# A change to a kernel

A Trainium2 kernel in raw Bass. Each change is traced through the code before it is run; then its result is given, and at the end why.

## The inputs

From the reference program:

~~~python
D_MODEL = 2048
BATCH = 1
SEQ = 256
DEPTH = 2
CHUNK = 64
N_EVEN = (DEPTH + 1) // 2
N_ODD = DEPTH // 2
A_HEADS = 8
A_DK = 128
A_DV = 128
A_WIDTH = A_HEADS * A_DV
B_GROUPS = 8
B_GROUP_DIM = 128
B_WIDTH = B_GROUPS * B_GROUP_DIM
SGU_BLOCK = 128
AB_IN = 4 * A_WIDTH + 2 * B_WIDTH
AB_MIX = A_WIDTH + B_WIDTH
C_HEADS = 32
C_KV_HEADS = 4
C_GROUP = C_HEADS // C_KV_HEADS
HEAD_DIM = 64
WINDOW = 128
WINDOW_CHUNKS = WINDOW // CHUNK
KW = WINDOW_CHUNKS * CHUNK
QKV_DIM = (C_HEADS + 2 * C_KV_HEADS) * HEAD_DIM
ATTN_SCALE = HEAD_DIM ** -0.5
NUM_BUCKETS = 32
MAX_DISTANCE = 128
D_FF = -(-8 * D_MODEL // (3 * 256)) * 256
EPS = 1e-6
kernel_name = "hybrid_hgrn2_sgu_swa_sink_trunk"
_drawn_inputs = setup_inputs
def setup_inputs(seed: int = 0) -> dict:
    key = jax.random.key(seed)
    ks = jax.random.split(key, 17)
    f32 = jnp.float32
    nrm = lambda k, shape, s: jax.random.normal(k, shape, f32) * s
    return {
        "x": nrm(ks[0], (BATCH, SEQ, D_MODEL), 1.0),
        "mix_norm": 1.0 + nrm(ks[1], (DEPTH, D_MODEL), 0.02),
        "ffn_norm": 1.0 + nrm(ks[2], (DEPTH, D_MODEL), 0.02),
        "final_norm": 1.0 + nrm(ks[3], (D_MODEL,), 0.02),
        "w_ab_in": nrm(ks[4], (N_EVEN, D_MODEL, AB_IN), D_MODEL ** -0.5),
        "a_lb_raw": nrm(ks[5], (N_EVEN, A_HEADS * A_DK), 1.0),
        "a_out_norm": 1.0 + nrm(ks[6], (N_EVEN, A_WIDTH), 0.02),
        "b_v_norm": 1.0 + nrm(ks[7], (N_EVEN, B_WIDTH), 0.02),
        "b_spatial_w": nrm(ks[8], (N_EVEN, B_GROUPS, SGU_BLOCK, SGU_BLOCK), SGU_BLOCK ** -0.5),
        "b_spatial_b": 1.0 + nrm(ks[9], (N_EVEN, B_GROUPS, SGU_BLOCK), 0.1),
        "w_ab_out": nrm(ks[10], (N_EVEN, AB_MIX, D_MODEL), AB_MIX ** -0.5),
        "w_qkv": nrm(ks[11], (N_ODD, D_MODEL, QKV_DIM), D_MODEL ** -0.5),
        "c_sinks": nrm(ks[12], (N_ODD, C_HEADS), 0.5),
        "w_c_out": nrm(ks[13], (N_ODD, C_HEADS * HEAD_DIM, D_MODEL), (C_HEADS * HEAD_DIM) ** -0.5),
        "rel_bias": nrm(ks[14], (NUM_BUCKETS, C_HEADS), 0.5),
        "w_ffn_in": nrm(ks[15], (DEPTH, D_MODEL, 2 * D_FF), D_MODEL ** -0.5),
        "w_ffn_out": nrm(ks[16], (DEPTH, D_FF, D_MODEL), D_FF ** -0.5),
    }
def setup_inputs(seed=0):
    import zlib
    import numpy as np
    out = dict(_drawn_inputs(seed))
    spreads = {}
    factors = {'mix_norm': 2.891,
     'ffn_norm': 8.621,
     'final_norm': 25.416,
     'a_out_norm': 18.354,
     'b_v_norm': 22.985,
     'c_sinks': 179.03,
     'b_spatial_b': 3.789,
     'rel_bias': 8.0}
    for name, (base, spread) in spreads.items():
        noise = np.random.default_rng([zlib.crc32(name.encode()), seed]).standard_normal(out[name].shape)
        drawn = base * np.exp(spread * noise) if base else spread * noise
        out[name] = __import__('jax').numpy.asarray(drawn.astype(out[name].dtype))
    for name, factor in factors.items():
        out[name] = (out[name] * factor).astype(out[name].dtype)
    return out
~~~

## The kernel

This version passes the check below. Parts that the changes do not touch are left out, as marked.

~~~python
import itertools
from contextlib import ExitStack
import concourse.bass as bass
import numpy as np
from concourse import mybir
F32 = mybir.dt.float32
F32R = mybir.dt.float32r
I32 = mybir.dt.int32
ALU = mybir.AluOpType
ACT = mybir.ActivationFunctionType
AX = mybir.AxisListType
P = 128
D = 2048
T = 256
NT = T // P
KT = D // P
W = 512
GROUPS = D // W
HEADS = 8
CHUNK = 64
D_FF = 5632
FB = D_FF // W
# ... lines 23 to 31 left out
C_KV = 4
# ... lines 33 to 37 left out
RING = 8
# ... lines 39 to 41 left out
R_ABO = R_AB + AB_ROUNDS
# ... lines 43 to 46 left out
R_CO = R_QKV + QKV_ROUNDS
R_F1 = R_CO + GROUPS
AB_COLS = [1024, 1536, 0, 512, 2048, 2560, 5120, 5632, 4096, 4608, 3072, 3584]
F_R, Q_R, I_R, V_R, U_R, GATE_R = range(0, 12, 2)
# ... lines 51 to 62 stand in the diff
def shape_constants():
    s = np.arange(P)[:, None]
    t = np.arange(P)[None, :]
    mats = [s == t, (s <= t) & (s // CHUNK == t // CHUNK)]
# ... lines 67 to 73 left out
def trunk(nc, x_in, final_norm, w_ab_in, a_lb_raw, b_v_norm, w_ab_out, w_qkv, c_sinks, w_c_out,
          rel_bias, w_ffn_in, w_ffn_out, cols_in, spatial_in, consts_in, onehot_in, out):
    ctx = ExitStack()
    with ctx:
        place = [-(-nc.sbuf_base // LINE) * LINE]
        def sb(name, shape, dt=F32, at=None):
            size = -(-4 * int(np.prod(shape[1:])) // 32) * 32
            if at is None:
                at = place[0]
                place[0] += size
            return nc.alloc_sbuf_tensor_at(name, shape, dt, offset=at)
        def sem(name):
            return ctx.enter_context(nc.semaphore(name))
        raw_at = place[0]
        raw = sb("raw", [P, RAWS, 2 * W])
        hi_at = place[0]
        w_hi = sb("w_hi", [P, RING, 2 * W], F32R)
        lo_at = place[0]
        w_lo = sb("w_lo", [P, RING, 2 * W], F32R)
        x = sb("x", [P, NT, D])
        xT_hi = sb("xT_hi", [P, KT, T], F32R)
        xT_lo = sb("xT_lo", [P, KT, T], F32R)
        KB = 1024
# ... lines 97 to 103 stand in the diff
        ones = sb("ones", [P, 8])
        ssq = sb("ssq", [P, 5, NT, GROUPS])
        rms = sb("rms", [P, 5, NT])
# ... lines 107 to 122 left out
        bias = sb("bias", [P, C_KV, 2, 2, P], at=bias_at)
        bvn = sb("bvn", [P, 1024], at=bias_at)
# ... lines 125 to 129 left out
        mixT_hi = sb("mixT_hi", [P, KT, T], F32R, at=at_mix)
        mixT_lo = sb("mixT_lo", [P, KT, T], F32R, at=at_mix + 16 * KB)
# ... lines 132 to 135 left out
        swT = sb("swT", [P, HEADS, P], at=bias_at + 4 * KB)
# ... lines 137 to 140 left out
        mixB_hi = sb("mixB_hi", [P, HEADS, T], F32R, at=bias_at)
        mixB_lo = sb("mixB_lo", [P, HEADS, T], F32R, at=r1 + 20 * KB)
        o_sq = sb("o_sq", [P, NT, 1024], at=at_mix + 8 * KB)
# ... lines 144 to 169 stand in the diff
        qT_c = sb("qT_c", [P, 2, 4, 4, CHUNK], at=r1 + 8 * KB)
        k_c = sb("k_c", [P, NT, C_KV, 2, HD], at=r1 + 16 * KB)
        kT_c = sb("kT_c", [P, C_KV, T], at=r1 + 20 * KB)
# ... lines 173 to 176 left out
        rel_dram = nc.dram_tensor("rel_dram", [C_HEADS, CHUNK, 192], F32, kind="Internal").ap()
        hid_dram = nc.dram_tensor("hid_dram", [P, 4, 8 * 32], F32, kind="Internal").ap()
        x_dram = [nc.dram_tensor(f"x{i}_dram", [P, 4, 8 * 32], F32, kind="Internal").ap() for i in range(2)]
        ps = ctx.enter_context(nc.psum_tensor("ps", [P, 8, W], F32))
        PAIR = [ps[:, 2 * i:2 * i + 2, :] for i in range(4)]
        SIDE = [PAIR[2], PAIR[3]]
        flat = [pair.rearrange("p b n -> p (b n)") for pair in PAIR]
# ... lines 184 to 186 left out
        hi_ready, lo_ready, chunk_used = sem("hi_ready"), sem("lo_ready"), sem("chunk_used")
# ... lines 188 to 212 left out
        mh_ready, mixT_ready = sem("mh_ready"), sem("mixT_ready")
        silu_ready, hid_ready = sem("silu_ready"), sem("hid_ready")
        ht_done, hh_ready, hT_ready = sem("ht_done"), sem("hh_ready"), sem("hT_ready")
# ... lines 216 to 222 stand in the diff
        s_step, s_hi_ready, s_ready = sem("s_step"), sem("s_hi_ready"), sem("s_ready")
        y_copied, y_landed = sem("y_copied"), [sem("y0_landed"), sem("y1_landed")]
        qkv_read = sem("qkv_read")
# ... lines 226 to 236 left out
        def _(sp):
# ... lines 238 to 241 left out
            def load(r, s, view, k0, col):
                if not (isinstance(r, int) and r == 0 and s < RAWS):
                    sp.wait_ge(lo_ready, r * RING + (s + 1 - RAWS))
                sp.dma_start(raw[:, s % RAWS, :].rearrange("p (k n) -> p k n", k=2),
                             view[:, bass.ds(k0, 2), bass.ds(col, W)]).then_inc(landed[s % RAWS], 16)
            def load_round(r, view, col, first=0):
                for s in range(first, RING):
                    load(r, s, view, 2 * s, col)
            def load_output(base, view, order):
                for c, (n, k0) in enumerate(order):
                    load(base + c // RING, c % RING, view, k0, n * W)
            xv = x_in[0].rearrange("(t p) d -> p t d", p=P)
            def load_x(g):
                sp.dma_start(x[:, :, g * W:(g + 1) * W], xv[:, :, g * W:(g + 1) * W]).then_inc(x_in_s[g + 1], 16)
            load(0, 0, ab_w, 0, AB_COLS[0])
            for b in range(2):
                sp.dma_start(x[:, :, b * T:(b + 1) * T], xv[:, :, b * T:(b + 1) * T]).then_inc(x_in_s[b], 16)
# ... lines 259 to 268 left out
            def load_ffn(layer, base):
                w1 = w_ffn_in[layer].rearrange("(k p) n -> p k n", p=P)
                w2 = w_ffn_out[layer].rearrange("(k p) n -> p k n", p=P)
                def down(r, f):
# ... lines 273 to 279 stand in the diff
                            parts.append((dst[:, half:4:2, :], w1[:, 2 * GROUPS_UP[g][1]:2 * GROUPS_UP[g][1] + 2, bass.ds(f * W + half * D_FF, W)]))
                        else:
# ... lines 282 to 293 stand in the diff
                    for g in range(BLOCK_GROUPS):
                        load_group(f, g, f == 1)
# ... lines 296 to 302 stand in the diff
                sp.wait_ge(group_used, group_at(0, FB - 1) + BLOCK_GROUPS)
                for j in range(first, last):
                    for h2 in range(2):
                        for pp in range(2):
                            head = 8 * j + 2 * pp + h2
                            src = bass.AP(tensor=rel_dram.tensor,
                                          offset=rel_dram.offset + head * CHUNK * 192 + CHUNK - 1,
                                          ap=[[191, CHUNK], [4 * CHUNK * 192, 2], [1, P]])
                            sp.dma_start(bias[pp * CHUNK:(pp + 1) * CHUNK, j, h2, :, :], src).then_inc(bias_in, 16)
# ... lines 312 to 319 left out
            for t in range(NT):
                for n, (g, ready) in enumerate(((3, y_dve), (0, y_act), (2, y_dve), (1, y_act))):
                    sp.wait_ge(ready, 2 * t + n // 2 + 1)
                    sp.dma_start(ov[:, t, g * W:(g + 1) * W], x[:, t, g * W:(g + 1) * W]).then_inc(stored, 16)
            sp.wait_ge(stored, 16 * GROUPS * NT)
        @block.gpsimd
        def _(pool):
# ... lines 327 to 329 left out
            def carry_out(f, layer):
                pool.wait_ge(hid_turned, f + (layer * (FB - 1) + 1))
                pool.dma_start(hid_dram, hid_blk[:, :, :, :, :].rearrange("p j k t b -> p j (k t b)")).then_inc(hid_out, 16)
            def carry_in(f, layer):
# ... lines 334 to 336 left out
                for j in range(4):
                    src = bass.AP(tensor=hid_dram.tensor, offset=hid_dram.offset + j * 256,
                                  ap=[[1024, 32], [32 * 1024, 4], [1, 256]])
                    pool.dma_start(hid_rows[32 * j:32 * (j + 1), :, :, :, :].rearrange("p i k t b -> p i (k t b)"),
                                   src).then_inc(hid_in, 16)
            def add_y(f, layer, n):
                pool.wait_ge(y_copied, (layer * BLOCKS + f) * GROUPS + n + 1)
                pool.dma_start(x[:, :, n * W:(n + 1) * W], y[n % 2][:, :, :],
                               accum_op=ALU.add).then_inc(y_landed[n % 2], 16)
            def carry_x(layer, n):
# ... lines 347 to 352 left out
                for j in range(4):
                    src = bass.AP(tensor=x_dram[i].tensor, offset=x_dram[i].offset + j * 256,
                                  ap=[[1024, 32], [32 * 1024, 4], [1, 256]])
                    pool.dma_start(x_rows[i][32 * j:32 * (j + 1), :, :, :, :].rearrange("p i k t b -> p i (k t b)"),
                                   src).then_inc(x_rows_in[i], 16)
# ... lines 358 to 372 left out
        def _(act):
            def hi(r, s):
                act.wait_ge(landed[s % RAWS], r * (16 * RING // RAWS) + 16 * (s // RAWS + 1))
                if not (isinstance(r, int) and r == 0):
                    act.wait_ge(chunk_used, r * RING + (s + 1 - RING))
                act.activation(w_hi[:, s, :], raw[:, s % RAWS, :], ACT.Copy).then_inc(hi_ready, 1)
            def his(r, first, last):
                for s in range(first, last):
                    hi(r, s)
# ... lines 382 to 437 left out
            def read_round(r, fn, dst, c0):
                act.wait_ge(chunk_used, RING * (r + 1))
# ... lines 440 to 499 left out
            def turned_his(item, hi_part, k0, scale):
                act.wait_ge(item_done, item + 1)
                for b in range(2):
                    for h in range(2):
                        k = k0 + 2 * b + h
                        ins = act.mul(hi_part[:, k, :], SIDE[item % 2][:, b, h * T:(h + 1) * T], scale(k))
# ... lines 506 to 542 left out
                xT_his(phase, 3, PAIR[pairs[3]])
                square_group(phase, 3)
            output_rounds(R_ABO, 1, ABO_PAIRS)
            def silu(f, layer, base):
                if isinstance(f, int) and f == 0:
                    act.wait_ge(chunk_used, RING * (base + 1))
                else:
                    act.wait_ge(out_step, f * 5 + (5 * (layer * BLOCKS - 1) + 4))
                for t in range(NT):
                    src = PAIR[0][:, t, :] if isinstance(f, int) and f == 0 else gu[:, t, :]
                    act.activation(hid[:, t, :], src, ACT.Silu,
                                   scale=rstd[:, 2 * layer + 1, t:t + 1]).then_inc(silu_ready, 1)
            def rows_hi(f, layer, hT_hi):
                act.wait_ge(hid_in, f * 64 + (layer * (FB - 1) + 1) * 64)
                act.copy(hT_hi[:, :, :].rearrange("p k (t i b) -> p (k t) i b", t=NT, i=4),
                         hid_rows[:, :, :, :, :].rearrange("p i k t b -> p (k t) i b")).then_inc(hh_ready, 2)
            def hT_his(f, layer, hT_hi):
                for b in range(2):
                    act.wait_ge(ht_done, 2 * layer + b + 1)
                    for h in range(2):
                        ins = act.copy(hT_hi[:, 2 * b + h, :], PAIR[2][:, b, h * T:(h + 1) * T])
# ... lines 564 to 585 stand in the diff
                act.wait_ge(group_used, f * BLOCK_GROUPS + (group_at(layer, 0) + LAST_STRASSEN + 1))
                act.wait_ge(hid_turned, f + layer * (FB - 1))
                act.copy(gu[:, 0, :], ps[:, 0, :]).then_inc(p1_copied, 1)
            def copy_y(f, layer, n):
                if isinstance(f, int) and f == 0:
                    if layer or n >= 2:
                        act.wait_ge(y_landed[n % 2], 16 * (layer * BLOCKS * 2 + n // 2))
                else:
                    act.wait_ge(y_landed[n % 2], f * 32 + 16 * (layer * BLOCKS * 2 + n // 2))
                act.wait_ge(group_used, f * BLOCK_GROUPS + (group_at(layer, 0) + BLOCK_GROUPS + N_UP + n + 1))
                act.copy(y[n % 2][:, :, :].rearrange("p t w -> p (t w)"), flat[n % 2]).then_inc(y_copied, 1)
            def ffn(layer, base):
                root(2 * layer + 1)
                act.wait_ge(rstd_ready, 2 * layer + 2)
                ahead(base + 1, 2)
                for n, i in enumerate((0, 2, 1, 3)):
                    act.wait_ge(s_step, 5 * layer + n + 2)
                    act.copy(s_hi[i][:, :, :], s_sum[:, i, :, :]).then_inc(s_hi_ready, 1)
                ahead(base + 1, 5)
                silu(0, layer, base)
                ahead(base + 1, 7)
                def block(f, first):
                    def hi_(g):
                        hi_group(f, layer, g, first, base)
                    before = 0 if isinstance(f, int) and f == 2 else f - 2
                    hi_(0)
# ... lines 612 to 614 left out
                    hi_(1)
                    if not first:
                        copy_y(before, layer, 2)
                    hi_(2)
                    if not first:
# ... lines 620 to 627 stand in the diff
                    hi_(11)
                    silu(f, layer, base)
                block(1, True)
                block(2, False)
                with act.Fori(3, FB - 1) as f:
                    block(f, False)
                block(FB - 1, False)
# ... lines 635 to 646 stand in the diff
            for g, (r, s, pair) in enumerate(((Q, 1, 0), (Q, 3, 1), (Q, 5, 2), (Q + 1, 0, 3))):
                ahead(r, s)
                xT_his(2, g, PAIR[pair])
# ... lines 650 to 652 left out
            def read_kv():
                act.wait_ge(chunk_used, RING * (R_QKV + 1))
# ... lines 655 to 663 left out
            def read_q(j):
                act.wait_ge(chunk_used, RING * (R_QKV + j + 2))
# ... lines 666 to 714 left out
            act.dma_start(fnorm[:, :], final_norm.rearrange("(a n) -> a n", a=1).broadcast_to([P, D])).then_inc(fnorm_in, 16)
# ... lines 716 to 733 left out
        def _(dve):
            def lo(r, s):
                dve.wait_ge(hi_ready, r * RING + (s + 1))
                dve.tensor_tensor(w_lo[:, s, :], raw[:, s % RAWS, :], w_hi[:, s, :], ALU.subtract).then_inc(lo_ready, 1)
            def los(r, first, last):
                for s in range(first, last):
                    lo(r, s)
# ... lines 741 to 778 left out
            def norm(phase):
                dve.wait_ge(squares, 2 * GROUPS * (phase + 1))
                dve.tensor_reduce(rms[:, phase, :], ssq[:, phase, :, :], AX.X, ALU.add).then_inc(f_chain, 1)
                f_count[0] += 1
                dve.wait_ge(f_chain, f_count[0])
                dve.tensor_scalar(rms[:, phase, :], rms[:, phase, :], 1.0 / D, EPS, ALU.mult, ALU.add).then_inc(mean_ready, 1)
# ... lines 785 to 827 left out
            for r in range(1, AB_ROUNDS):
# ... lines 829 to 855 left out
                if r == V_R + 2:
                    dve.wait_ge(v_squares, 1)
                    dve.tensor_scalar(v_rstd[:, :, :], v_sum[:, :, :], 1.0 / 1024, EPS, ALU.mult, ALU.add).then_inc(v_mean, 1)
# ... lines 859 to 901 left out
            dve.tensor_tensor(e1[:, :, 1, :], g1[:, :, 1, :],
                              g1[:, :, 0, CHUNK - 1:CHUNK].broadcast_to([P, HEADS, CHUNK]), ALU.add).then_inc(e_ready, 1)
# ... lines 904 to 908 left out
            for t in range(NT):
                dve.wait_ge(o_squares, t + 1)
                after(dve.tensor_reduce(o_sum[:, t, :], o_sq[:, t, :].rearrange("p (h d) -> p h d", h=HEADS), AX.X, ALU.add))
                dve.tensor_scalar(o_rstd[:, t, :], o_sum[:, t, :], 1.0 / P, EPS, ALU.mult, ALU.add).then_inc(o_mean, 1)
# ... lines 913 to 925 left out
            def add_group(n, banks):
                for t in range(NT):
                    ins = dve.tensor_tensor(x[:, t, n * W:(n + 1) * W], x[:, t, n * W:(n + 1) * W],
                                            banks[:, t, :], ALU.add)
                ins.then_inc(x_added, 1)
            def output_rounds(b, phase, pairs, order):
                ends = [max(c for c, (m, _) in enumerate(order) if m == n) for n in range(GROUPS)]
                def add(n):
                    dve.wait_ge(chunk_used, RING * b + ends[n] + 1)
# ... lines 935 to 937 left out
                add(0)
                turn_x_blocks(layer, 0)
                ahead(b + 2, 5)
                add(1)
# ... lines 942 to 946 left out
                add(2)
# ... lines 948 to 951 left out
                add(3)
# ... lines 953 to 955 left out
            def hidden(f, layer, base):
                fresh = isinstance(f, int) and f == 0
                if fresh:
                    dve.wait_ge(chunk_used, RING * (base + 2))
                else:
                    dve.wait_ge(out_step, f * 5 + 5 * layer * BLOCKS)
                for t in range(NT):
                    dve.wait_ge(silu_ready, f * 2 + (2 * FB * layer + t + 1))
                    dve.scalar_tensor_tensor(out=hid[:, t, :], in0=PAIR[1][:, t, :] if fresh else gu[:, 2 + t, :],
                                             scalar=rstd[:, 2 * layer + 1, t:t + 1], in1=hid[:, t, :],
                                             op0=ALU.mult, op1=ALU.mult).then_inc(hid_ready, 1)
            def turn_blocks(f, layer):
# ... lines 968 to 970 left out
                for t in range(NT):
                    ins = dve.transpose(hid_blk[:, :, :, t, :].rearrange("p j k b -> p k j b"), hid[:, t, :])
                ins.then_inc(hid_turned, 1)
            def rows_lo(f, layer, hT_hi, hT_lo):
                dve.wait_ge(hh_ready, f * 2 + (2 * FB * layer + 2))
                dve.tensor_tensor(hT_lo[:, :, :].rearrange("p k (t i b) -> p (k t) i b", t=NT, i=4),
                                  hid_rows[:, :, :, :, :].rearrange("p i k t b -> p (k t) i b"),
                                  hT_hi[:, :, :].rearrange("p k (t i b) -> p (k t) i b", t=NT, i=4),
                                  ALU.subtract).then_inc(hT_ready, 2)
            def hT_los(f, layer, hT_hi, hT_lo):
                for b in range(2):
                    dve.wait_ge(hh_ready, f * 2 + (2 * FB * layer + b + 1))
                    for h in range(2):
                        ins = dve.tensor_tensor(hT_lo[:, 2 * b + h, :], PAIR[2][:, b, h * T:(h + 1) * T],
                                                hT_hi[:, 2 * b + h, :], ALU.subtract)
                    ins.then_inc(hT_ready, 1)
# ... lines 987 to 994 stand in the diff
                a11, a21 = x_sum[:, :, 0, 0:P], x_sum[:, :, 0, P:T]
                a12, a22 = x_sum[:, :, 1, 0:P], x_sum[:, :, 1, P:T]
                dve.wait_ge(s_step, 5 * layer + 1)
                step(0, a21, a22, ALU.add)
                step(2, a21, a11, ALU.subtract)
                dve.wait_ge(s_step, 5 * layer + 2)
                step(1, s_sum[:, 0, :, :], a11, ALU.subtract)
                dve.wait_ge(s_step, 5 * layer + 4)
                step(3, a12, s_sum[:, 1, :, :], ALU.subtract)
            def sums_lo(layer):
# ... lines 1005 to 1023 stand in the diff
                ins = dve.tensor_tensor(lo_part[:, 0:4, :].rearrange("p s w -> p (s w)"),
                                        src[:, :, :].rearrange("p s w -> p (s w)"),
# ... lines 1026 to 1038 stand in the diff
                dve.wait_ge(p1_copied, f + layer * BLOCKS)
                dve.tensor_tensor(u_mid[:, :], ps[:, 1, :], gu[:, 0, :], ALU.add).then_inc(out_step, 1)
                dve.wait_ge(out_step, step + 1)
                dve.tensor_tensor(gu[:, 1:3, :], ps[:, 2:4, :], u_mid[:, :].rearrange("p (o w) -> p o w", o=1).broadcast_to([P, 2, W]),
                                  ALU.add).then_inc(out_step, 1)
                dve.wait_ge(out_step, step + 2)
                dve.tensor_tensor(gu[:, 3, :], ps[:, 3, :], gu[:, 1, :], ALU.add).then_inc(out_step, 1)
            def out_parts(f, layer):
                step = f * 5 + 5 * (layer * BLOCKS - 1)
                dve.wait_ge(group_used, f * BLOCK_GROUPS + (group_at(layer, 0) + N_UP))
                dve.wait_ge(out_step, step + 3)
                for i in range(2):
                    dve.tensor_tensor(gu[:, 2 * i:2 * i + 2, :], ps[:, 4 + 2 * i:6 + 2 * i, :], gu[:, 2 * i:2 * i + 2, :],
                                      ALU.add).then_inc(out_step, 1)
            def ffn(layer, base):
                norm(2 * layer + 1)
                sum_tokens(layer)
                ahead(base + 1, 0)
                sums(layer)
# ... lines 1058 to 1074 stand in the diff
                    group(f, layer, 11)
                    hidden(f, layer, base)
                    if not last:
                        turn_blocks(f, layer)
                block(1, True, False)
                with dve.Fori(2, FB - 1) as f:
# ... lines 1081 to 1089 stand in the diff
            def add_last(n, r):
                layer = 0 if r == Y else 1
                dve.wait_ge(y_landed[n % 2], 16 * ((layer + 1) * BLOCKS * 2 - 1 + n // 2))
                dve.wait_ge(chunk_used, r * RING + 2 * n + 2)
# ... lines 1094 to 1110 left out
            for pp in range(2):
                src = sink_rows[pp * CHUNK:(pp + 1) * CHUNK, :].rearrange("p (j a b h) -> p j h a b", j=C_KV, a=2, b=2)
                for j in range(C_KV):
                    ins = dve.tensor_copy(sink[pp * CHUNK:(pp + 1) * CHUNK, j, :, :], src[:, j, :, :, pp])
            ins.then_inc(sink_ready, 1)
            def logits(j):
# ... lines 1117 to 1119 left out
                for n in range(4):
                    k0 = CHUNK if n == 0 else 0
                    for h2 in range(2):
                        ins = dve.scalar_tensor_tensor(
                            out=probs[:, n, 2 * h2:2 * h2 + 2, k0:],
                            in0=SIDE[n // 2][:, h2, n % 2 * T:(n % 2 + 1) * T].rearrange("p (b k) -> p b k", b=2)[:, :, k0:],
                            scalar=HD ** -0.5, in1=bias[:, j, h2, :, k0:], op0=ALU.mult, op1=ALU.add)
# ... lines 1127 to 1140 left out
            def normalize(j, half):
                m = slice(2 * half, 2 * half + 2)
                dve.wait_ge(exp_ready, 2 * j + half + 1)
                after(dve.tensor_tensor(denom[:, m, :], denom[:, m, :], sink_exp[:, m, :], ALU.add))
# ... lines 1145 to 1154 left out
            def cT_los(j):
                for b in range(2):
                    dve.wait_ge(ch_ready, 2 * j + b + 1)
                    m = lambda a: a[:, 4 * j:4 * j + 4, b * P:(b + 1) * P].rearrange("p k (n q) -> p n k q", n=2)
                    for n in range(2):
                        ins = dve.tensor_tensor(m(mixT_lo)[:, n], SIDE[0][:, b, n * T:(n + 1) * T].rearrange("p (k q) -> p k q", k=4),
# ... lines 1161 to 1201 left out
            def add_tile(t):
                c = slice((GROUPS - 1) * W, D)
                dve.wait_ge(last_tile, t + 1)
                dve.tensor_tensor(x[:, t, c], x[:, t, c], SIDE[1][:, t, :], ALU.add).then_inc(x_added, 1)
            def norm_tile(t):
                dve.wait_ge(squares, 2 * GROUPS * 5 - 1 + t)
                after(dve.tensor_reduce(rms[:, 4, t:t + 1], ssq[:, 4, t:t + 1, :], AX.X, ALU.add))
                dve.tensor_scalar(rms[:, 4, t:t + 1], rms[:, 4, t:t + 1], 1.0 / D, EPS, ALU.mult, ALU.add).then_inc(mean_ready, 1)
# ... lines 1210 to 1219 left out
            dve.wait_ge(y_landed[1], 16 * 2 * BLOCKS * 2)
# ... lines 1221 to 1227 left out
        def _(pe):
            def chunk(r, s, a_hi, a_lo, banks, k0, first, last):
                pe.wait_ge(lo_ready, r * RING + (s + 1))
# ... lines 1231 to 1236 left out
                ins.then_inc(chunk_used, 1)
# ... lines 1238 to 1240 left out
            def fresh_round(r, base, between):
                for s in range(RING):
                    pe.wait_ge(xT_ready, base + s + 1)
# ... lines 1244 to 1276 left out
            def pair_products(item, t, lhs, rhs):
                dst = side_item(item)
# ... lines 1279 to 1282 left out
            def turn_tokens(item, src):
                dst = side_item(item)
# ... lines 1285 to 1292 left out
            for t in range(NT):
                pe.wait_ge(lf_ready, t + 1)
                dst = side_item(t)
# ... lines 1296 to 1330 left out
            for t in range(NT):
                dst = side_item(20 + t)
# ... lines 1333 to 1356 left out
            def output_chunks(base, order, pairs, first, last):
                for c in range(first, last):
                    n, k0 = order[c]
                    mine = [i for i, (m, _) in enumerate(order) if m == n]
                    hi_part, lo_part, k = (mixB_hi, mixB_lo, k0 - 8) if base == R_ABO and k0 >= 8 else (mixT_hi, mixT_lo, k0)
                    chunk(base + c // RING, c % RING, hi_part, lo_part, PAIR[pairs[n]], k, c == mine[0], c == mine[-1])
            def abo(first, last):
                output_chunks(R_ABO, ABO_ORDER, ABO_PAIRS, first, last)
# ... lines 1365 to 1397 left out
            def turn_hidden(f, layer):
                pe.wait_ge(hid_ready, f * 2 + (2 * FB * layer + 2))
                for b in range(2):
                    for h in range(2):
                        for t in range(NT):
                            c = (2 * b + h) * P
                            ins = pe.transpose(PAIR[2][:, b, h * T + t * P:h * T + (t + 1) * P], hid[:, t, c:c + P], ident)
                    ins.then_inc(ht_done, 1)
            def down(r, f, layer, first, last, hT_hi, hT_lo):
                for s in range(first, last):
# ... lines 1408 to 1413 left out
            def product(bank, a_hi, a_lo, w_hi_part, w_lo_part, first, last):
                for i, (a, w) in enumerate(((a_hi, w_hi_part), (a_hi, w_lo_part), (a_lo, w_hi_part))):
                    ins = pe.matmul(bank, a, w, start=first and i == 0, stop=last and i == 2)
# ... lines 1417 to 1423 stand in the diff
                        ts = slice(t * P, (t + 1) * P)
                        bank = ((P2, P4), (P3, C22))[q % 2][t]
                        ins = product(bank, xT_hi[:, k, ts], xT_lo[:, k, ts], hi_part[:, q, :], lo_part[:, q, :],
# ... lines 1427 to 1433 stand in the diff
                s_part = lambda i: (s_hi[i][:, p, :], s_lo[i][:, p, :])
                for bank, a, slot, alone in ((P1, x_part(2 * p, t0), 0, True), (P6, s_part(1), 4, True),
# ... lines 1436 to 1445 stand in the diff
                        ts = slice(t * P, (t + 1) * P)
                        ins = product(PAIR[n % 2][:, t, :], hT[0][0][:, k, ts], hT[0][1][:, k, ts],
                                      hi_part[:, k, :], lo_part[:, k, :], k == 0, k == 3)
                ins.then_inc(group_used, 1)
            def ffn(layer, base, between):
                phase = 2 * layer + 1
                pe.wait_ge(xT_ready, 8 * phase + 4)
                fresh_round(base, 8 * phase, between)
                chunks(base + 1, 0, 8, *X, PAIR[1])
                def block(f, first, last):
                    for g in range(BLOCK_GROUPS):
                        if g == 0 and not first:
                            pe.wait_ge(out_step, f * 5 + 5 * (layer * BLOCKS - 1))
                        if g == 1 and first:
                            pe.wait_ge(silu_ready, 2 * FB * layer + 2)
                            pe.wait_ge(hid_ready, 2 * FB * layer + 2)
                            pe.wait_ge(s_ready, 4 * (layer + 1))
                        if g == 1 and not first:
                            pe.wait_ge(y_copied, f * 4 + 4 * (layer * BLOCKS - 1))
                        if g == N_UP:
                            pe.wait_ge(hT_ready, f * 2 + 2 * FB * layer)
                            pe.wait_ge(out_step, f * 5 + (5 * (layer * BLOCKS - 1) + 1))
                        if g == N_UP + 1:
                            pe.wait_ge(out_step, f * 5 + (5 * (layer * BLOCKS - 1) + 3))
                        if g >= N_UP + 2:
                            pe.wait_ge(y_copied, f * 4 + (4 * (layer * BLOCKS - 1) + g - N_UP - 1))
                        if last and g == BLOCK_GROUPS - 1:
                            turn_hidden(f, layer)
                        pe.wait_ge(group_lo_ready, f * BLOCK_GROUPS + (group_at(layer, 0) + g + 1))
                        if g >= N_UP:
                            down_group(g)
                        elif GROUPS_UP[g][0] == "strassen":
# ... lines 1478 to 1486 left out
            down(Y, FB - 1, 0, 0, 4, *hT[1])
            pe.wait_ge(y_copied, GROUPS * BLOCKS)
            turn_x(2, 0, PAIR[0], x_count(1, 1, 0))
            down(Y, FB - 1, 0, 4, 6, *hT[1])
            turn_x(2, 1, PAIR[1], x_count(1, 1, 1))
            down(Y, FB - 1, 0, 6, 8, *hT[1])
# ... lines 1493 to 1497 left out
            for j in range(C_KV):
                for t in range(NT):
                    ins = pe.transpose(side[0][:, j * T + t * P:j * T + (t + 1) * P],
# ... lines 1501 to 1503 left out
            def turn_q(j):
# ... lines 1505 to 1507 left out
                for k in range(4):
                    for t in range(NT):
                        ins = pe.transpose(side[1][:, k * T + t * P:k * T + (t + 1) * P],
# ... lines 1511 to 1591 left out
            pe.wait_ge(lo_ready, RING * (r + 1))
# ... lines 1593 to 1605 left out
def group_at(layer, f):
    return (layer * BLOCKS + f - 1) * BLOCK_GROUPS
# ... lines 1608 to 1636 left out
~~~

## The check

Each version is built for the chip and then run in the instruction-level simulator with its race detector on. The run must end, and the outputs must be finite and agree with the reference within bounds. A version can fail by a data race, a semaphore race, a deadlock, NaN or inf, wrong values, a read of memory that it has not written, or a refusal by the build. The simulator fills memory that was never written with NaN and refuses most reads of bytes that still belong to an earlier tile. The race detector takes semaphore waits and drains, with what follows from them, as order. Queue order serves between TensorE's matmuls and transposes, except in the row-tile case below; on another engine it does not order a compute instruction's write after an earlier compute instruction's read, whatever the distance. It also counts as data races, when nothing orders them, two engines on one PSUM bank and 32-partition quadrant, reads included; two matmuls from different row tiles of one tiling mode into one bank and quadrant; and two Pool instructions in which different Q7 cores both read or both write the same 16 partitions, the cores being counted from each operand's start partition. A wait on an engine's compute instruction covers its earlier compute instructions. Most reads of SBUF or PSUM bytes last written under another tensor's name are refused, padding included.

## Change 1, to the kernel above

~~~diff
--- before.py
+++ after.py
@@ -51,12 +51,13 @@
 QKV_COLS = [2048, 0, 512, 1024, 1536]
 LEVELS = [1, 2, 4, 8, 16, 32, 64]
 BLOCKS = FB - 1
-GROUPS_UP = [("plain", 4), ("strassen", 0), ("strassen", 1), ("plain", 5),
-             ("plain", 6), ("strassen", 2), ("strassen", 3), ("plain", 7)]
+GROUPS_UP = [("plain", 5), ("strassen", 0), ("strassen", 1), ("strassen", 2),
+             ("plain", 6), ("strassen", 3), ("strassen", 4), ("plain", 7)]
 N_UP = len(GROUPS_UP)
 BLOCK_GROUPS = N_UP + GROUPS
 LAST_STRASSEN = max(g for g, (kind, _) in enumerate(GROUPS_UP) if kind == "strassen")
 HI_DONE = list(itertools.accumulate([2 if kind == "strassen" else 1 for kind, _ in GROUPS_UP] + [1] * GROUPS))
+PAIRS = sum(kind == "strassen" for kind, _ in GROUPS_UP)
 STRASSEN_BEFORE = [sum(kind == "strassen" for kind, _ in GROUPS_UP[:g]) for g in range(N_UP)]
 C_IDENT, C_CAUSAL, C_MASK = 0, 1, 2
 N_CONST = 2 + len(LEVELS)
@@ -97,7 +98,7 @@
         bias_at = place[0]
         scratch = bias_at + 8 * KB
         place[0] = scratch + 76 * KB
-        s_lo0 = sb("s0_lo", [P, 4, P], F32R)
+        u_mid = sb("u_mid", [P, W])
         consts = sb("consts", [P, N_CONST, P])
         junk = sb("junk", [P, W])
         cols = sb("cols", [P, 80])
@@ -144,26 +145,26 @@
         u_b = sb("u_b", [P, NT, 1024], at=r1 + 28 * KB)
         gate = sb("gate", [P, NT, 1024], at=r1 + 36 * KB)
         end = r1 + 44 * KB
-        group_hi = [sb("g0_hi", [P, 4, W], F32R, at=hi_at), sb("g1_hi", [P, 7, W], F32R, at=bias_at),
-                    sb("g2_hi", [P, 7, W], F32R, at=hi_at + 16 * KB), sb("g3_hi", [P, 4, W], F32R, at=hi_at + 8 * KB)]
-        group_lo = [sb("g0_lo", [P, 4, W], F32R, at=lo_at), sb("g1_lo", [P, 7, W], F32R, at=bias_at + 14 * KB),
-                    sb("g2_lo", [P, 7, W], F32R, at=lo_at + 16 * KB), sb("g3_lo", [P, 4, W], F32R, at=lo_at + 8 * KB)]
-        pair_raw = [sb("p0_raw", [P, 4, W], at=raw_at), sb("p1_raw", [P, 4, W], at=raw_at + 8 * KB),
-                    sb("p2_raw", [P, 4, W], at=bias_at + 28 * KB)]
-        w_sum = sb("w_sum", [P, 3, W], at=bias_at + 36 * KB)
-        s_hi = [sb(f"s{i}_hi", [P, 4, P], F32R, at=bias_at + (42 + 2 * i) * KB) for i in range(4)]
-        s_lo = [s_lo0] + [sb(f"s{i}_lo", [P, 4, P], F32R, at=bias_at + (48 + 2 * i) * KB) for i in range(1, 4)]
-        s_sum = sb("s_sum", [P, 4, 4, P], at=bias_at + 56 * KB)
-        gu = sb("gu", [P, 4, W], at=bias_at + 64 * KB)
-        hid = sb("hid", [P, NT, W], at=bias_at + 64 * KB)
-        hid_rows = sb("hid_rows", [P, 4, 4, NT, 32], at=bias_at + 68 * KB)
-        hid_blk = sb("hid_blk", [P, 4, 4, NT, 32], at=bias_at + 72 * KB)
+        group_hi = [sb("g0_hi", [P, 4, W], F32R, at=bias_at), sb("g1_hi", [P, 7, W], F32R, at=hi_at),
+                    sb("g2_hi", [P, 7, W], F32R, at=hi_at + 14 * KB), sb("g3_hi", [P, 7, W], F32R, at=bias_at + 8 * KB)]
+        raw_places = [raw_at, raw_at + 8 * KB] + [lo_at + 8 * KB * i for i in range(4)]
+        group_raw = [sb(f"g{i}_raw", [P, 4, W], at=place_) for i, place_ in enumerate(raw_places)]
+        group_lo = [sb(f"g{i}_lo", [P, 4, W], F32R, at=place_) for i, place_ in enumerate(raw_places)]
+        w_sum = [None] + [sb(f"w{i}_sum", [P, 3, W], at=bias_at + (16 + 6 * i) * KB) for i in range(1, 4)]
+        sum_lo = [None] + [sb(f"w{i}_lo", [P, 3, W], F32R, at=bias_at + (16 + 6 * i) * KB) for i in range(1, 4)]
+        s_size = 512 * PAIRS
+        s_hi = [sb(f"s{i}_hi", [P, PAIRS, P], F32R, at=bias_at + 40 * KB + i * s_size) for i in range(4)]
+        s_lo = [sb(f"s{i}_lo", [P, PAIRS, P], F32R, at=bias_at + 50 * KB + i * s_size) for i in range(4)]
+        s_sum = sb("s_sum", [P, 4, PAIRS, P], at=bias_at + 60 * KB)
+        x_sum = sb("x_sum", [P, PAIRS, 2, T], at=bias_at + 22 * KB)
+        gu = sb("gu", [P, 4, W], at=bias_at + 68 * KB)
+        hid = sb("hid", [P, NT, W], at=bias_at + 68 * KB)
+        hid_rows = sb("hid_rows", [P, 4, 4, NT, 32], at=bias_at + 72 * KB)
+        hid_blk = sb("hid_blk", [P, 4, 4, NT, 32], at=hi_at + 28 * KB)
         y = [sb(f"y{i}", [P, NT, W], at=bias_at + (76 + 4 * i) * KB) for i in range(2)]
-        x_sum = sb("x_sum", [P, 4, 2, T], at=bias_at + 76 * KB)
-        u_mid = sb("u_mid", [P, W], at=hi_at + 30 * KB)
-        hT = [(sb("h0T_hi", [P, 4, T], F32R, at=bias_at + 56 * KB), sb("h0T_lo", [P, 4, T], F32R, at=bias_at + 60 * KB)),
-              (sb("h1T_hi", [P, 4, T], F32R, at=bias_at + 72 * KB), sb("h1T_lo", [P, 4, T], F32R, at=bias_at + 36 * KB))]
-        fnorm = sb("fnorm", [P, D], at=bias_at + 42 * KB)
+        hT = [(sb("h0T_hi", [P, 4, T], F32R, at=bias_at + 60 * KB), sb("h0T_lo", [P, 4, T], F32R, at=bias_at + 64 * KB)),
+              (sb("h1T_hi", [P, 4, T], F32R, at=bias_at + 72 * KB), sb("h1T_lo", [P, 4, T], F32R, at=bias_at + 22 * KB))]
+        fnorm = sb("fnorm", [P, D], at=bias_at + 40 * KB)
         x_blk = [sb(f"x{i}_blk", [P, 4, 4, NT, 32], at=r1 + (28 + 4 * i) * KB) for i in range(2)]
         x_rows = [sb(f"x{i}_rows", [P, 4, 4, NT, 32], at=r1 + (36 + 4 * i) * KB) for i in range(2)]
         q_c = sb("q_c", [P, 2, NT, W], at=r1)
@@ -216,7 +217,7 @@
         hid_turned, hid_out, hid_in = sem("hid_turned"), sem("hid_out"), sem("hid_in")
         x_turned = sem("x_turned")
         x_out, x_rows_in = [sem("x0_out"), sem("x1_out")], [sem("x0_rows_in"), sem("x1_rows_in")]
-        pair_landed = [sem(f"pair{i}_landed") for i in range(3)]
+        pair_landed = [sem(f"pair{i}_landed") for i in range(6)]
         sum_step, group_hi_ready, group_lo_ready, group_used = (
             sem(n) for n in ("sum_step", "group_hi_ready", "group_lo_ready", "group_used"))
         p1_copied, out_step = sem("p1_copied"), sem("out_step")
@@ -273,7 +274,7 @@
                     for s in range(RING):
                         load(r, s, w2, f * 4 + s % 2 * 2, s // 2 * W)
                 def load_group(f, g, first):
-                    dst = pair_raw[g % 3]
+                    dst = group_raw[g % 6]
                     parts = []
                     for half in range(2):
                         if g < N_UP:
@@ -282,12 +283,14 @@
                             n = g - N_UP
                             parts.append((dst[:, 2 * half:2 * half + 2, :],
                                           w2[:, bass.ds(f * 4 + (2 * half - 4), 2), n * W:(n + 1) * W]))
-                    if first and g < 3:
+                    if first and g < 2:
                         sp.wait_ge(lo_ready, RING * (base + 2) if g else RING * (base + 2) - 2)
+                    elif first and g < 6:
+                        sp.wait_ge(chunk_used, RING * (base + 1) + 2 * g - 2)
                     else:
-                        sp.wait_ge(group_lo_ready, f * BLOCK_GROUPS + (group_at(layer, 0) + g - 2))
+                        sp.wait_ge(group_used, f * BLOCK_GROUPS + (group_at(layer, 0) + g - 5))
                     for part, src in parts:
-                        sp.dma_start(part, src).then_inc(pair_landed[g % 3], 16)
+                        sp.dma_start(part, src).then_inc(pair_landed[g % 6], 16)
                 load_round(base, w1, 0)
                 load_round(base + 1, w1, D_FF)
                 for f in range(1, FB):
@@ -296,7 +299,7 @@
                 last = group_at(layer, FB - 1)
                 for s in range(RING):
                     if s in (0, 2):
-                        sp.wait_ge(group_lo_ready, last + 10 + s // 2)
+                        sp.wait_ge(group_used, last + 7 + s // 2)
                     load(base + 2, s, w2, (FB - 1) * 4 + s % 2 * 2, s // 2 * W)
             def load_bias(first, last):
                 sp.wait_ge(rel_out, 16)
@@ -564,22 +567,22 @@
                     ins.then_inc(hh_ready, 1)
             def free_group(f, layer, g, first, base):
                 if first and g < 4:
-                    act.wait_ge(chunk_used, RING * (base + 1) + (2, 0, 8, 4)[g])
+                    act.wait_ge(chunk_used, RING * base + (0, 12, 15, 0)[g])
                 else:
                     act.wait_ge(group_used, f * BLOCK_GROUPS + (group_at(layer, 0) + g - 3))
             def hi_group(f, layer, g, first, base):
                 free_group(f, layer, g, first, base)
-                src, dst = pair_raw[g % 3], group_hi[g % 4]
+                src, dst = group_raw[g % 6], group_hi[g % 4]
                 if g < N_UP and GROUPS_UP[g][0] == "strassen":
-                    n = 3 * (STRASSEN_BEFORE[g] - 4)
-                    act.wait_ge(sum_step, f * 12 + (layer * BLOCKS * 12 + n + 1))
+                    n = 3 * (STRASSEN_BEFORE[g] - PAIRS)
+                    act.wait_ge(sum_step, f * (3 * PAIRS) + (layer * BLOCKS * 3 * PAIRS + n + 1))
                     act.copy(dst[:, 0:4, :].rearrange("p s w -> p (s w)"),
                              src[:, :, :].rearrange("p s w -> p (s w)")).then_inc(group_hi_ready, 1)
-                    act.wait_ge(sum_step, f * 12 + (layer * BLOCKS * 12 + n + 3))
+                    act.wait_ge(sum_step, f * (3 * PAIRS) + (layer * BLOCKS * 3 * PAIRS + n + 3))
                     act.copy(dst[:, 4:7, :].rearrange("p s w -> p (s w)"),
-                             w_sum[:, :, :].rearrange("p s w -> p (s w)")).then_inc(group_hi_ready, 1)
+                             w_sum[g % 4][:, :, :].rearrange("p s w -> p (s w)")).then_inc(group_hi_ready, 1)
                 else:
-                    act.wait_ge(pair_landed[g % 3], f * 128 + (32 * (group_at(layer, 0) // 3 + g // 3 + 1)))
+                    act.wait_ge(pair_landed[g % 6], f * 64 + (32 * (group_at(layer, 0) // 6 + g // 6 + 1)))
                     act.copy(dst[:, 0:4, :].rearrange("p s w -> p (s w)"),
                              src[:, :, :].rearrange("p s w -> p (s w)")).then_inc(group_hi_ready, 1)
             def copy_p1(f, layer):
@@ -620,8 +623,12 @@
                         copy_y(before, layer, 3)
                     hi_(3)
                     hi_(4)
-                    rows_hi(f - 1, layer, hT[0][0])
-                    for g in range(5, 10):
+                    if not first:
+                        rows_hi(f - 1, layer, hT[0][0])
+                    hi_(5)
+                    if first:
+                        rows_hi(f - 1, layer, hT[0][0])
+                    for g in range(6, 10):
                         hi_(g)
                     copy_p1(f, layer)
                     hi_(10)
@@ -635,12 +642,13 @@
                 copy_y(FB - 2, layer, 0)
                 copy_y(FB - 2, layer, 1)
                 last = base + FFN_ROUNDS - 1
-                act.wait_ge(group_used, group_at(layer, FB - 1) + 9)
-                his(last, 0, 2)
+                act.wait_ge(group_used, group_at(layer, FB - 1) + 10)
+                his(last, 0, 3)
                 copy_y(FB - 2, layer, 2)
                 hT_his(FB - 1, layer, hT[1][0])
+                act.wait_ge(group_used, group_at(layer, FB - 1) + 11)
+                his(last, 3, 6)
                 copy_y(FB - 2, layer, 3)
-                his(last, 2, 6)
                 done[0] = last * RING + 6
             ffn(0, R_F0)
             Q = R_QKV
@@ -987,8 +995,8 @@
             def sum_tokens(layer):
                 dve.wait_ge(xT_ready, 8 * (2 * layer + 1) + 4)
                 dve.tensor_tensor(x_sum[:, :, :, :].rearrange("p k o t -> p (k o t)"),
-                                  xT_hi[:, 0:8, :].rearrange("p k t -> p (k t)"),
-                                  xT_lo[:, 0:8, :].rearrange("p k t -> p (k t)"), ALU.add).then_inc(s_step, 1)
+                                  xT_hi[:, 0:2 * PAIRS, :].rearrange("p k t -> p (k t)"),
+                                  xT_lo[:, 0:2 * PAIRS, :].rearrange("p k t -> p (k t)"), ALU.add).then_inc(s_step, 1)
             def sums(layer):
                 def step(i, in0, in1, op):
                     dve.tensor_tensor(s_sum[:, i, :, :], in0, in1, op).then_inc(s_step, 1)
@@ -1005,19 +1013,21 @@
                 for n, i in enumerate((0, 2, 1, 3)):
                     dve.wait_ge(s_hi_ready, 4 * layer + n + 1)
                     dve.tensor_tensor(s_lo[i][:, :, :], s_sum[:, i, :, :], s_hi[i][:, :, :], ALU.subtract).then_inc(s_ready, 1)
-            def sum_group(f, layer, g):
-                b, w = pair_raw[g % 3], w_sum
-                n = 3 * (STRASSEN_BEFORE[g] - 4)
-                step = f * 12 + (layer * BLOCKS * 12 + n)
-                dve.wait_ge(pair_landed[g % 3], f * 128 + (32 * (group_at(layer, 0) // 3 + g // 3 + 1)))
+            def sum_group(f, layer, g, first):
+                b, w = group_raw[g % 6], w_sum[g % 4]
+                n = 3 * (STRASSEN_BEFORE[g] - PAIRS)
+                step = f * (3 * PAIRS) + (layer * BLOCKS * 3 * PAIRS + n)
+                dve.wait_ge(pair_landed[g % 6], f * 64 + (32 * (group_at(layer, 0) // 6 + g // 6 + 1)))
                 dve.tensor_tensor(b[:, 1, :], b[:, 1, :], b[:, 0, :], ALU.subtract).then_inc(sum_step, 1)
                 dve.wait_ge(sum_step, step + 1)
+                if not first or g >= 4:
+                    dve.wait_ge(group_used, f * BLOCK_GROUPS + (group_at(layer, 0) + g - 3))
                 dve.tensor_tensor(w[:, 0, :], b[:, 3, :], b[:, 1, :], ALU.subtract).then_inc(sum_step, 1)
                 dve.wait_ge(sum_step, step + 2)
                 dve.tensor_tensor(w[:, 1:3, :], b[:, 0:4:2, :], w[:, 0:1, :].broadcast_to([P, 2, W]),
                                   ALU.subtract).then_inc(sum_step, 1)
             def lo_group(f, layer, g):
-                src, hi_part, lo_part = pair_raw[g % 3], group_hi[g % 4], group_lo[g % 4]
+                src, hi_part, lo_part = group_raw[g % 6], group_hi[g % 4], group_lo[g % 6]
                 strassen = g < N_UP and GROUPS_UP[g][0] == "strassen"
                 ready = f * HI_DONE[-1] + ((layer * BLOCKS - 1) * HI_DONE[-1] + HI_DONE[g])
                 dve.wait_ge(group_hi_ready, ready - 1 if strassen else ready)
@@ -1026,13 +1036,13 @@
                                         hi_part[:, 0:4, :].rearrange("p s w -> p (s w)"), ALU.subtract)
                 if strassen:
                     dve.wait_ge(group_hi_ready, ready)
-                    ins = dve.tensor_tensor(lo_part[:, 4:7, :].rearrange("p s w -> p (s w)"),
-                                            w_sum[:, :, :].rearrange("p s w -> p (s w)"),
+                    ins = dve.tensor_tensor(sum_lo[g % 4][:, :, :].rearrange("p s w -> p (s w)"),
+                                            w_sum[g % 4][:, :, :].rearrange("p s w -> p (s w)"),
                                             hi_part[:, 4:7, :].rearrange("p s w -> p (s w)"), ALU.subtract)
                 ins.then_inc(group_lo_ready, 1)
-            def group(f, layer, g):
+            def group(f, layer, g, first=False):
                 if g < N_UP and GROUPS_UP[g][0] == "strassen":
-                    sum_group(f, layer, g)
+                    sum_group(f, layer, g, first)
                 lo_group(f, layer, g)
             def out_sums(f, layer):
                 step = f * 5 + 5 * (layer * BLOCKS - 1)
@@ -1058,17 +1068,21 @@
                 ahead(base + 1, 2)
                 sums_lo(layer)
                 ahead(base + 1, 7)
-                group(1, layer, 0)
-                group(1, layer, 1)
+                group(1, layer, 0, True)
+                group(1, layer, 1, True)
                 hidden(0, layer, base)
-                group(1, layer, 2)
                 turn_blocks(0, layer)
+                group(1, layer, 2, True)
                 def block(f, first, last):
                     for g in range(3 if first else 0, 5):
-                        group(f, layer, g)
-                    rows_lo(f - 1, layer, *hT[0])
-                    for g in range(5, 10):
-                        group(f, layer, g)
+                        group(f, layer, g, first)
+                    if not first:
+                        rows_lo(f - 1, layer, *hT[0])
+                    group(f, layer, 5, first)
+                    if first:
+                        rows_lo(f - 1, layer, *hT[0])
+                    for g in range(6, 10):
+                        group(f, layer, g, first)
                     out_sums(f, layer)
                     group(f, layer, 10)
                     out_parts(f, layer)
@@ -1081,9 +1095,16 @@
                     block(f, False, False)
                 block(FB - 1, False, True)
                 last = base + FFN_ROUNDS - 1
+                used = group_at(layer, FB - 1) + 9
+                dve.wait_ge(group_used, used)
                 los(last, 0, 2)
+                dve.wait_ge(group_used, used + 1)
+                los(last, 2, 3)
                 hT_los(FB - 1, layer, *hT[1])
-                los(last, 2, 6)
+                los(last, 3, 4)
+                dve.wait_ge(group_used, used + 2)
+                los(last, 4, 6)
+                dve.wait_ge(group_used, used + 3)
                 done[0] = last * RING + 6
             ffn(0, R_F0)
             Y, Q = R_QKV - 1, R_QKV
@@ -1417,7 +1438,7 @@
                 return ins
             P1, P6, P7, P5, P2, P4, P3, C22 = (ps[:, i, :] for i in range(8))
             def plain_group(g, first, last):
-                hi_part, lo_part = group_hi[g % 4], group_lo[g % 4]
+                hi_part, lo_part = group_hi[g % 4], group_lo[g % 6]
                 for q in range(4):
                     k = 2 * GROUPS_UP[g][1] + q // 2
                     for t in range(NT):
@@ -1427,7 +1448,7 @@
                                       first and q < 2, last and q >= 2)
                 ins.then_inc(group_used, 1)
             def strassen_group(g, first, last):
-                hi_part, lo_part = group_hi[g % 4], group_lo[g % 4]
+                hi_part, lo_part, sums_lo = group_hi[g % 4], group_lo[g % 6], sum_lo[g % 4]
                 p = GROUPS_UP[g][1]
                 t0, t1 = slice(0, P), slice(P, T)
                 x_part = lambda k, ts: (xT_hi[:, k, ts], xT_lo[:, k, ts])
@@ -1436,10 +1457,11 @@
                                              (P7, s_part(2), 5, True), (P5, s_part(0), 1, True),
                                              (P2, x_part(2 * p + 1, t0), 2, False), (P4, x_part(2 * p + 1, t1), 6, False),
                                              (P3, s_part(3), 3, False)):
-                    ins = product(bank, *a, hi_part[:, slot, :], lo_part[:, slot, :], alone and first, alone and last)
+                    w_lo_part = lo_part[:, slot, :] if slot < 4 else sums_lo[:, slot - 4, :]
+                    ins = product(bank, *a, hi_part[:, slot, :], w_lo_part, alone and first, alone and last)
                 ins.then_inc(group_used, 1)
             def down_group(g):
-                hi_part, lo_part = group_hi[g % 4], group_lo[g % 4]
+                hi_part, lo_part = group_hi[g % 4], group_lo[g % 6]
                 n = g - N_UP
                 for k in range(4):
                     for t in range(NT):
~~~

### Trace

1. The diff, in order.
 - Tables: `GROUPS_UP` now has strassen pairs 0 to 4 at g = 1, 2, 3, 5, 6 and plain 5, 6, 7 at g = 0, 4, 7. `PAIRS` is new.
 - `u_mid` takes the allocated spot of `s_lo0`.
 - The overlaid buffers move: `group_hi`, six `group_raw`/`group_lo`, `w_sum`, `sum_lo`, `s_hi`, `s_lo`, `s_sum`, `x_sum`, `gu`, `hid`, `hid_rows`, `hid_blk`, `hT`, `fnorm`.
 - `pair_landed` grows to six semaphores.
 - SP: `load_group` and the last round wait on `chunk_used`/`group_used`.
 - ACT: `free_group` thresholds, `hi_group` counts, the place of `rows_hi`, and the tail.
 - DVE: `sum_tokens` extent, `sum_group` with a `first` wait, `lo_group`, the order of `turn_blocks` and group 2, the place of `rows_lo`, and the tail.
 - PE: the lo operands come from `group_lo[g % 6]` and `sum_lo[g % 4]`.

2. Counts. PAIRS = 5, N_UP = 8, BLOCK_GROUPS = 12, BLOCKS = 10. HI_DONE runs 1, 3, 5, 7, 8, 10, 12, 13, 14 to 17. Every block has 12 groups, so each of six slots lands twice at 32, giving 64 per block. For f = 1, layer 0, `group_at(0, 0)` = -12 and the g = 0 threshold is 64 + 32 * (-2 + 0 + 1) = 32; for g = 6 it is 64. For f = 2, g = 0 it is 96. Sum steps are 15 per block: at f = 1, g = 1, 15 + 0 + 3 * (0 - 5) + 1 = 1; at g = 6, n = -3, giving 13 to 15. These agree.

3. Are first loads into freed ring space safe? `group_raw[2..5]` stand at lo_at + 0, 8, 16, 24 KiB, each two 4 KiB slots of `w_lo`. Waits are chunk_used >= 8(base+1) + 2g - 2, so +2 at g = 2 and +8 at g = 5, which is exactly those slots of round base+1. For g = 0 and 1 the waits on `lo_ready` are RING*(base+2) - 2 and RING*(base+2), which cover raw slots 0, 1 and then 2, 3 with four raw slots. Steady loads for g wait for group g - 6 to be used: group_at + g - 5 is the count after g - 6. This closes.

4. Are first writes of `group_hi` safe? `g1_hi` covers hi_at 0 to 14 KiB, ring slots 0 to 3, freed at 8*base + 12. `g2_hi` covers 14 to 28 KiB, slots 3 to 6, freed at +15. `hid_blk` covers 28 to 32 KiB, slot 7; `turn_blocks(0)` follows `hidden(0)`, which waited for RING*(base+2). All three match.

5. Sizes of the bias_at overlay, in KiB. `g0_hi` 0 to 8, `g3_hi` 8 to 22, `w1..w3` 22 to 40. `s_hi` is four times 2.5, 40 to 50, and `s_lo` 50 to 60. `s_sum` is [P, 4, 5, P] at 60: 4 * 5 * 128 * 4 = 10240 bytes, so 60 to 70. `gu` runs from 68 to 76, `hid` from 68 to 72, `hid_rows` 72 to 76, `y` 76 to 84. `s_sum` and `hid` therefore share 68 to 70. In detail `s_sum[:, 3]` spans 67.5 to 70, and `hid[:, 0, :]` is 512 * 4 = 2 KiB at 68 to 70. In the old layout `s_sum` ended at 64, where `hid` began.

6. Is the overlap ordered? The readers of `s_sum[:, 3]` are ACT's `act.copy(s_hi[i]...)` with i = 3, and DVE's `s_lo[3]` subtraction in `sums_lo`, which waits `s_hi_ready` 4*layer + 4. The first writer of `hid[:, 0, :]` is `silu(0, layer, base)` on ACT. Its only wait is `act.wait_ge(chunk_used, RING * (base + 1))`, the end of PE's round base. Those chunks wait for `lo_ready` up to 8*(base+1), which DVE reaches before `sums`. Nothing from `sums_lo` enters that chain.

7. Could `ahead(base + 1, 5)` on ACT, between the copies and `silu`, bring the order? Its last chunk is s = 5. `hi` waits `landed[1]`; that load waited for lo_ready >= 8*(base+1) + 2, meaning DVE's `lo(base+1, 1)`. DVE does lo 0 in `ahead(base + 1, 0)` and lo 1 in `ahead(base + 1, 2)`, both ahead of `sums_lo`. Its `chunk_used` wait is 8*base + 6, also earlier. The subtraction into `s_lo[3]` signals `s_ready`, whose printed waiter is PE at `g == 1 and first`; ACT has no wait on it before `silu(0)`. Even the ACT read in the `s_hi[3]` copy has no wait that returns to ACT before the ACT write, and queue order does not serve for a write after a read there. The suspicion stands for both pairs, in the first layer already. The body of `ahead` is left out, but its visible use is to run chunks up to the given position.

8. Could `s_step` or `rstd_ready` help? The ACT waits on `s_step` reach 5*layer + 5, which is the production of `s_sum[:, 3]`, not its consumption. `rstd_ready` comes before. Neither closes it.

9. Remaining places. `x_sum` 22 to 32 lies under `w1_sum` and part of `w2_sum`; its DVE reads end with the step for `s_sum[3]`, and DVE later waits `s_hi_ready`, which follows that step, so the later write of w1 is ordered. `w{i}_lo` shares bytes with `w{i}_sum` in place, the same form as `group_raw`/`group_lo`: each element is read before its overwrite by one instruction. In `sum_group` the new wait, group_at + g - 3, frees the slot of g - 4. `h0T` at 60 to 68 reuses `s_sum` after PE's and DVE's `s_ready`-covered work. The engine and dtype of each new operand stay as before, SBUF on DVE and ACT.

10. Weighing. Counts, semaphores and group-buffer hand-overs agree. The failing place is 68 to 70 KiB: the 10 KiB `s_sum` runs into `hid`, and `silu(0)` writes it with no order after the reads of `s_sum[:, 3]`. The detector would meet this on every schedule. Should `silu` really run first, the read would be of another tensor's bytes, but that is only possible, as `silu` also waits for PE. The forecast is a data race.

Verdict before the run: it fails with a data race (chance of passing: 6 in 100).

### Result

The version failed with a data race.

~~~text
RaceCondition: Single-core race (core 0)
WRITE(hid_131) without proper synchronization with prior op READ(s_sum_128) which is DVE instruction #357, but this WRITE is only synchronized with DVE instructions through #352.
Prior Instruction I-4362 : DVE TensorTensor wait:S[s_hi_ready]>=4 out=[dt.float32r@s3_lo_127_set:[[640, 128], [1, 640]]] in=[dt.float32@s_sum_128_set+1920:[[2560, 128], [1, 640]], dt.float32r@s3_hi_123_set:[[640, 128], [1, 640]]] op=AluOpType.subtract  update:S[s_ready]++1
Current Instruction I-2438 : ACT Activation wait:S[chunk_used]>=136 out=[dt.float32@hid_131_set:[[1024, 128], [1, 512]]] in=[dt.float32@ps_set:[[4096, 128], [1, 512]], 0, dt.float32@rstd_62_set+2:[[10, 128], [1, 1]], 0] func=ActivationFunctionType.Silu  update:S[silu_ready]++1
~~~

## Trying a fix

Step 7 found it: I-4362 is the `s_lo[3]` subtraction reading `s_sum_128`; I-2438 is `silu(0)` writing `hid_131` with only `chunk_used` 136 as its own wait, and ACT is covered through DVE #352, not #357. A wait on the fourth `s_ready` supplies both missing orders and keeps the layout.

~~~diff
--- before.py
+++ after.py
@@ -549,4 +549,5 @@
             def silu(f, layer, base):
                 if isinstance(f, int) and f == 0:
+                    act.wait_ge(s_ready, 4 * (layer + 1))
                     act.wait_ge(chunk_used, RING * (base + 1))
                 else:
~~~

`s_ready` at 4 * (layer + 1) follows the last DVE read of `s_sum`, which itself waited for ACT's fourth `s_hi` copy, so both reads precede `silu(0)`. No deadlock is expected: `sums_lo` needs only those copies and chunks that ACT issues before `silu(0)`, and the next layer's increments come after this wait. The remaining risk is a second overlap hidden in the moved layout, likely against left-out lines; the recount of the ring and tail waits found none. Chance of passing: 84 in 100.

The patched version failed with a data race.

~~~text
RaceCondition: Single-core race (core 0)
WRITE(g1_lo_109) without proper synchronization with prior op READ(g1_raw_103) which is DVE instruction #366, but this WRITE is only synchronized with DVE instructions through #365.
Prior Instruction I-4382 : DVE TensorTensor wait:S[sum_step]>=2 out=[dt.float32@w1_sum_114_set+512:[[1536, 128], [1, 1024]]] in=[dt.float32@g1_raw_103_set:[[2048, 128], [1024, 2], [1, 512]], dt.float32@w1_sum_114_set:[[1536, 128], [0, 2], [1, 512]]] op=AluOpType.subtract  update:S[sum_step]++1
Current Instruction I-4384 : DVE TensorTensor wait:S[group_hi_ready]>=2 out=[dt.float32r@g1_lo_109_set:[[2048, 128], [1, 2048]]] in=[dt.float32@g1_raw_103_set:[[2048, 128], [1, 2048]], dt.float32r@g1_hi_99_set:[[3584, 128], [1, 2048]]] op=AluOpType.subtract 
~~~

### A second try, on top of the first

The first fault is gone; another that it hid now shows. `g1_lo_109` lies in place over `g1_raw_103`. I-4382, DVE #366, is the third `sum_group` instruction, reading `b[:, 0:4:2, :]`. I-4384, in `lo_group`, overwrites those bytes after `group_hi_ready` 2, which is `ready - 1` for g = 1 (HI_DONE 3). ACT's first copy, the one counted, waited only for `sum_step` n + 1, so DVE is covered through #365. DVE queue order does not cover the later read. The change's placing of `group_lo` at `raw_places` set this off. ACT's second copy waits for `sum_step` n + 3, so the write needs the full `ready`. One wait in `lo_group` mends all five strassen groups, and makes the wait before the `sum_lo` write redundant.

~~~diff
--- before.py
+++ after.py
@@ -1032,10 +1032,9 @@
                 strassen = g < N_UP and GROUPS_UP[g][0] == "strassen"
                 ready = f * HI_DONE[-1] + ((layer * BLOCKS - 1) * HI_DONE[-1] + HI_DONE[g])
-                dve.wait_ge(group_hi_ready, ready - 1 if strassen else ready)
+                dve.wait_ge(group_hi_ready, ready)
                 ins = dve.tensor_tensor(lo_part[:, 0:4, :].rearrange("p s w -> p (s w)"),
                                         src[:, :, :].rearrange("p s w -> p (s w)"),
                                         hi_part[:, 0:4, :].rearrange("p s w -> p (s w)"), ALU.subtract)
                 if strassen:
-                    dve.wait_ge(group_hi_ready, ready)
                     ins = dve.tensor_tensor(sum_lo[g % 4][:, :, :].rearrange("p s w -> p (s w)"),
                                             w_sum[g % 4][:, :, :].rearrange("p s w -> p (s w)"),
~~~

The second ACT copy follows all three sum steps, so every DVE read of the raw slot and of `w_sum` precedes the in-place writes. That copy needs only those sums and the slot already freed for the first copy, so no cycle arises, and no count changes. What remains is a third hidden overlap in later blocks, the tail or the second layer; the printed hand-overs recount cleanly, but left-out lines keep some doubt. Chance of passing: 82 in 100.

The patched version passed the check.

The run confirms both orders together, not the second alone; it was not run on a chip. The patch cures the race but over-orders: the first four parts' subtraction now awaits ACT's second copy. Try 2's "the write needs the full `ready`" is too strict: `ready - 1` together with a DVE wait for `sum_step` n + 3 would also order that write after the three sum instructions. Try 2's "so DVE is covered through #365" misattributes: ACT's first copy proves one sum step; DVE's own `sum_step` n + 2 wait adds #365. Try 1's forecast put a further overlap "likely against left-out lines"; it lay in printed lines. No further place shows.

## Why change 1 failed

The deciding rule is the check's: between compute instructions outside TensorE only semaphore waits and drains, with what follows from them, give order, and queue order does not put one's write after another's earlier read. For `hid`, nothing leads from the last reads of `s_sum` to ACT's write. In the passing kernel `s_sum` ended at 64 KiB, where `hid` began, so the same weak wait protected different bytes.

The second fault falls under the same rule within one engine. ACT's first copy does not prove that DVE's third sum instruction has finished reading the raw slot. In the passing kernel `group_lo` stood apart from `pair_raw`, so the wait for `ready - 1` guarded no overwrite of that slot.

The Trainium skill's architecture overview likewise calls unsynchronised access to shared memory a real hazard. A chip can lose the first race, and `s_lo[3]` is then computed partly from silu values; that was not run.

The trace in hindsight. The forecast was right. Steps 5 to 7 decided it, with the right bytes, read and missing wait.

Step 9 is false: "the same form as `group_raw`/`group_lo`: each element is read before its overwrite by one instruction". The third instruction of `sum_group` also reads `b[:, 0:4:2, :]`, in the bytes that `lo_group` then overwrites. Step 10's "group-buffer hand-overs agree" falls with it. The first try's run showed this second race, and the patched version closes it with the wait for the full `ready`.

Step 3's "four raw slots" and step 7's +2 rest on the omitted `RAWS`; step 7 also rested on the omitted body of `ahead`, and the first message settles that doubt.

To carry over. When overlaid buffers grow or become in-place aliases, list every reader of the shared bytes, including earlier instructions on the writer's own engine. Then name the wait or drain, or the chain of them, by which each new writer learns that every one of those readers has finished; between compute instructions queue order serves only between TensorE's matmuls and transposes, except in the check's row-tile case.
